# A change to a kernel

A Trainium2 kernel in Tile. Each change is traced through the code before it is run; then its result is given, and at the end why.

## The inputs

From the reference program:

~~~python
D_MODEL = 1024
BATCH = 1
SEQ = 256
DEPTH = 2
GRID_W = 64
CTX_LEN = 256
N_GROUPS = 4
GROUP_W = D_MODEL // 4
MIX_W = 4 * GROUP_W
SUB_W = GROUP_W // N_GROUPS
CHUNK = 128
POOL_WINDOWS = (2, 4, 8, 16)
MLA_HEADS = 4
QK_NOPE = 64
QK_ROPE = 32
V_HEAD = 64
QK_HEAD = QK_NOPE + QK_ROPE
Q_LORA = 3 * D_MODEL // 16
KV_LORA = D_MODEL // 8
ROPE_BASE = 10000.0
Q_BLOCK = 128
D_FF = 7 * D_MODEL // 2
N_EXPERTS = 8
TOP_K = 2
N_ADA = 6
EPS = 1e-6
N_DENSE = (DEPTH + 1) // 2
N_MOE = DEPTH // 2
OFF_A = 0
OFF_B = OFF_A + 2 * GROUP_W
OFF_CQ = OFF_B + GROUP_W
OFF_CKV = OFF_CQ + Q_LORA
OFF_CKR = OFF_CKV + KV_LORA
OFF_D = OFF_CKR + QK_ROPE
IN_W = OFF_D + GROUP_W
kernel_name = 'hybrid_parallel_groups_dit_block'
_drawn_inputs = setup_inputs
def setup_inputs(seed: int = 0) -> dict:
    key = jax.random.key(seed)
    ks = iter(jax.random.split(key, 40))
    def nrm(shape, scale):
        return jax.random.normal(next(ks), shape, jnp.float32) * scale
    def gain(shape, noise=0.02):
        return 1.0 + nrm(shape, noise)
    D = D_MODEL
    return {
        'x': nrm((BATCH, SEQ, D), 1.0),
        'c': nrm((BATCH, D), 1.0),
        'ctx': nrm((BATCH, CTX_LEN, D), 1.0),
        'c_ctx': nrm((D,), 1.0),
        'ada_w': nrm((DEPTH, D, N_ADA * D), 0.5 * D ** -0.5),
        'ada_b': nrm((DEPTH, N_ADA * D), 0.02),
        'norm1_g': gain((DEPTH, D)),
        'w_in': nrm((DEPTH, D, IN_W), D ** -0.5),
        'gmlp_norm_g': gain((DEPTH, GROUP_W)),
        'spatial_w': nrm((DEPTH, N_GROUPS, CHUNK, CHUNK), CHUNK ** -0.5),
        'spatial_b': gain((DEPTH, N_GROUPS, CHUNK)),
        'pool_w': nrm((DEPTH, N_GROUPS, SUB_W, SUB_W), SUB_W ** -0.5),
        'pool_scale': gain((DEPTH, GROUP_W), 0.1),
        'q_norm_g': gain((DEPTH, Q_LORA)),
        'w_uq': nrm((DEPTH, Q_LORA, MLA_HEADS * QK_HEAD), Q_LORA ** -0.5),
        'kv_norm_g': gain((DEPTH, KV_LORA)),
        'w_ukv': nrm((DEPTH, KV_LORA, MLA_HEADS * (QK_NOPE + V_HEAD)), KV_LORA ** -0.5),
        'qk_q_g': gain((DEPTH, QK_HEAD)),
        'qk_k_g': gain((DEPTH, QK_HEAD)),
        'fourier_w': nrm((DEPTH, GROUP_W, GROUP_W), GROUP_W ** -0.5),
        'w_out': nrm((DEPTH, MIX_W, D), MIX_W ** -0.5),
        'norm2_g': gain((DEPTH, D)),
        'ffn_w_gate': nrm((N_DENSE, D, D_FF), D ** -0.5),
        'ffn_w_up': nrm((N_DENSE, D, D_FF), D ** -0.5),
        'ffn_w_down': nrm((N_DENSE, D_FF, D), D_FF ** -0.5),
        'router_w': nrm((N_MOE, D, N_EXPERTS), D ** -0.5),
        'moe_w_gate': nrm((N_MOE, N_EXPERTS, D, D_FF), D ** -0.5),
        'moe_w_up': nrm((N_MOE, N_EXPERTS, D, D_FF), D ** -0.5),
        'moe_w_down': nrm((N_MOE, N_EXPERTS, D_FF, D), D_FF ** -0.5),
    }
def setup_inputs(seed=0):
    import zlib
    import numpy as np
    out = dict(_drawn_inputs(seed))
    spreads = {}
    factors = {'ctx': 5.045,
     'norm1_g': 4.306,
     'gmlp_norm_g': 8.0,
     'spatial_b': 8.0,
     'pool_scale': 2.672,
     'q_norm_g': 8.0,
     'kv_norm_g': 8.0,
     'qk_q_g': 8.0,
     'qk_k_g': 8.0,
     'norm2_g': 3.465}
    for name, (base, spread) in spreads.items():
        noise = np.random.default_rng([zlib.crc32(name.encode()), seed]).standard_normal(out[name].shape)
        drawn = base * np.exp(spread * noise) if base else spread * noise
        out[name] = jnp.asarray(drawn.astype(out[name].dtype))
    for name, factor in factors.items():
        out[name] = (out[name] * factor).astype(out[name].dtype)
    return out
~~~

## The kernel

This version passes the check below. Parts that the changes do not touch are left out, as marked.

~~~python
from contextlib import ExitStack
import numpy as np
import concourse.bass as bass
import concourse.bacc as bacc
import concourse.tile as tile
from concourse import mybir
from concourse.bass_utils import run_bass_kernel_spmd
F32 = mybir.dt.float32
F32R = mybir.dt.float32r
I32 = mybir.dt.int32
AF = mybir.ActivationFunctionType
ALU = mybir.AluOpType
AX = mybir.AxisListType
PSUM = bass.MemoryType.PSUM
D = 1024
T = 256
KT = 8
FF = 3584
NCH = 14
NE = 8
EPS = 1e-6
SCALE = 96 ** -0.5
_o = 0
CST = {}
# ... lines 25 to 28 left out
NCST = _o
_o = 0
PRS = {}
# ... lines 32 to 34 left out
NPRS = _o
_o = 0
PRB = {}
# ... lines 38 to 41 left out
NPRB = _o
def _consts():
    c = np.zeros((128, NCST), np.float32)
    def put(n, a):
        c[:, CST[n][0]:CST[n][1]] = a
# ... lines 47 to 60 left out
    col = np.tile(np.arange(64, dtype=np.float32), 4)
# ... lines 62 to 69 left out
    ic = np.zeros((2, 128, 256), np.float32)
    for g, w in enumerate((2, 4, 8, 16)):
        lo = np.clip(t - w // 2, 0, 256)
        hi = np.clip(t - w // 2 + w, 0, 256)
# ... lines 74 to 79 left out
def _pt(v):
    return v.reshape(-1, 128).T
def _layout(i):
# ... lines 83 to 87 left out
    for l in range(2):
        s = np.zeros((128, NPRS), np.float32)
        b = np.zeros((128, NPRB), np.float32)
        def ps(n, v):
            s[:, PRS[n][0]:PRS[n][0] + v.shape[1]] = v
        def pb(n, v):
            b[:v.shape[0], PRB[n][0]:PRB[n][0] + v.shape[1]] = v
# ... lines 95 to 128 left out
        for u in range(5):
            c5 = cat[:, :, u]
            if u < 3:
                wi[u] = c5.reshape(8, 128, 2, 128).transpose(1, 2, 0, 3).reshape(128, 2048)
            else:
                wi[u] = c5.transpose(1, 0, 2).reshape(128, 2048)
        a[f"win{l}"] = wi
        a[f"wcq{l}"] = w[:, 768:896].reshape(8, 128, 128).transpose(1, 0, 2).reshape(128, 1024)
        w = i["w_out"][l]
        if l == 0:
            w = w.reshape(8, 128, 4, 2, 128).transpose(2, 1, 3, 0, 4)
        else:
            w = w.reshape(4, 2, 128, 1024)[[3, 0, 1, 2]].transpose(0, 2, 1, 3)
        a[f"wout{l}"] = w.reshape(4, 128, 2048)
    a["ada0"] = i["ada_w"][0].reshape(8, 128, 24, 256).transpose(2, 1, 0, 3).reshape(24, 128, 2048)
    a["ada1"] = i["ada_w"][1].T.reshape(24, 2, 128, 1024).transpose(0, 2, 1, 3).reshape(24, 128, 2048)
    def units(g, u, d, fm):
        n = g.shape[0]
        o = np.empty((n, NCH, 3, 128, 2048), np.float32)
        for q, w in enumerate((g, u)):
            if fm:
                w = w.reshape(n, 8, 128, NCH, 2, 128).transpose(0, 3, 2, 4, 1, 5)
            else:
                w = w.reshape(n, 8, 128, NCH, 256).transpose(0, 3, 2, 1, 4)
            o[:, :, q] = w.reshape(n, NCH, 128, 2048)
        o[:, :, 2] = d.reshape(n, NCH, 2, 128, 1024).transpose(0, 1, 3, 2, 4).reshape(n, NCH, 128, 2048)
        return o.reshape(n * NCH * 3, 128, 2048)
    a["ffn"] = units(i["ffn_w_gate"], i["ffn_w_up"], i["ffn_w_down"], True)
    a["moe"] = units(i["moe_w_gate"][0], i["moe_w_up"][0], i["moe_w_down"][0], False)
    return {k: np.ascontiguousarray(v, dtype=np.float32) for k, v in a.items()}
MARKS = []
def MARK(nc, label):
    MARKS.append((nc.next_id(), label))
def build(tc, I, out):
    nc = tc.nc
    V, S, G, PE = nc.vector, nc.scalar, nc.gpsimd, nc.tensor
    mark = MARK
    def pool(name, side=None, **kw):
        if kw.get("space") != bass.MemoryType.DRAM:
            kw["reuse_waits"] = "tile"
        st = ExitStack()
        return st.enter_context(tc.tile_pool(name=name, side=side, **kw)), st.close
    per, per_close = pool("per", bufs=1, side="left")
# ... lines 172 to 174 left out
    def weights(name, nraw, nw):
        wps.append((*pool(name, bufs=2, side="left"), nraw, nw))
    def ring(kind):
        i = 2 if kind == "raw" else 3
        n = turns[kind] % sum(w[i] for w in wps)
        turns[kind] += 1
        for w in wps:
            if n < w[i]:
                return w[0], w[i]
            n -= w[i]
    more = []
    def raw_unit(src, n=2048):
        turns["unit"] += 1
        i = turns["unit"] % (len(more) + sum(w[2] for w in wps))
        if i < len(more):
            r = more[i]()
            if isinstance(r, list):
                for k, h in enumerate(r):
                    nc.sync.dma_start(h, src[:, k * 1024:k * 1024 + 1024])
                return r
        else:
            wp, bufs = ring("raw")
            r = wp.tile([128, n], F32, tag="raw", bufs=bufs, name="raw")
        nc.sync.dma_start(r, src)
        return r
    def split(r):
        wp, bufs = ring("split")
        hi = wp.tile([128, 1024], F32R, tag="wh", bufs=bufs, name="wh")
        S.activation(hi, r, AF.Copy)
        lo = wp.tile([128, 1024], F32R, tag="wl", bufs=bufs, name="wl")
        V.tensor_tensor(out=lo, in0=r, in1=hi.bitcast(F32), op=ALU.subtract)
        return hi, lo
    def halves(src, n=2048):
        r = raw_unit(src, n)
        return [split(h) for h in (r if isinstance(r, list) else [r[:, a:a + 1024] for a in range(0, n, 1024)])]
    def mm3(o, wh, wl, rh, rl, start, stop, **kw):
        PE.matmul(o, wh, rh, start=start, stop=False, **kw)
        PE.matmul(o, wh, rl, start=False, stop=False, **kw)
        PE.matmul(o, wl, rh, start=False, stop=stop, **kw)
    def hilo(hi, lo, src):
        S.activation(hi, src, AF.Copy)
        V.tensor_tensor(out=lo, in0=src, in1=hi.bitcast(F32), op=ALU.subtract)
    cst = per.tile([128, NCST], F32, name="cst")
    def C(n, a=0, b=None):
        lo, hi = CST[n]
        return cst[:, lo + a:hi if b is None else lo + b]
    cT = per.tile([128, 8, 2], F32, name="cT")
    xs = [per.tile([128, 8, 256], F32, name=f"x{s}") for s in range(2)]
    prs = [per.tile([128, NPRS], F32, name=f"prs{l}") for l in range(2)]
    prb = [None, None]
    early = CST["tri"][0]
    nc.sync.dma_start(cT, I["cT"])
    nc.sync.dma_start(cst[:, :early], I["cst"][:, :early])
    nc.sync.dma_start(prs[0], I["prs0"])
    def load_prb(l):
        prb[l] = per.tile([128, NPRB], F32, tag="prb", name=f"prb{l}")
        nc.sync.dma_start(prb[l], I[f"prb{l}"])
    def ps_(l, n, a=0, w=1):
        return prs[l][:, PRS[n][0] + a:PRS[n][0] + a + w]
    def pb_(l, n):
        return prb[l][:, PRB[n][0]:PRB[n][1]]
    ident = C("ident")
    ones = C("ones")
    ada = [per.tile([128, 48, 2], F32, name=f"ada{l}") for l in range(2)]
    c32 = per.tile([128, 8, 32], F32, name="c32")
    V.memset(c32, 0.0)
    S.activation(c32[:, :, 0:2], cT, AF.Silu)
    def adav(l, j, kt, s):
        return ada[l][:, j * 8 + kt, s:s + 1]
    a8, a8_close = pool("a8", bufs=7, side="right")
    tp, tp_close, tq_close = {}, None, None
    NB = {}
    def temps(name, **bufs):
        nonlocal tp_close, tq_close
        if tp_close is not None:
            tp_close()
            tq_close()
        tq, tq_close = pool(name + "q", bufs=1, side="right")
        tm, tp_close = pool(name, bufs=1, side="right")
        NB.update(bufs)
        tp.update({k: tq if k in ("t1", "t2") else tm for k in bufs})
    def t8(name, dt=F32R, shape=(128, 8, 256)):
        return a8.tile(list(shape), dt, tag="a8", name=name)
    def tt(tag, name, shape, dt=F32):
        return tp[tag].tile(list(shape), dt, tag=tag, bufs=NB[tag], name=name)
    def t4(name, shape=(128, 4, 256)):
        return tt("t4", name, shape)
    def t3(name):
        return tt("t3", name, (128, 2, 4, 96))
    def t2(name, shape=(128, 2, 256), dt=F32):
        return tt("t2", name, shape, dt)
    def t1(name, shape=(128, 256)):
        return tt("t1", name, shape)
    def ta(name, shape=(128, 256)):
        return tt("ta", name, shape)
    def tb(name, shape=(128, 512)):
        return TB(name, shape)
    adaw = {}
    aw = None
    def ada0_load(u, slot8):
        if not slot8:
            return raw_unit(I["ada0"][u]) if u < 20 else ada_raw(I["ada0"][u])
        r = aw if u > 7 else t8("adaw", F32, (128, 2048))
        nc.sync.dma_start(r, I["ada0"][u])
        return r
    def ada0_unit(u):
        mark(nc, f'ada0 {u}')
        r = adaw[u] if u in adaw else ada0_load(u, u % 2 == 0 and u < 20)
        ps = PS() if u < 8 else PW()
        for kt in range(8):
            j = kt % 4
            PE.matmul(ps[32 * j:32 * j + 32, :256], c32[:, kt, :], r[:, kt * 256:kt * 256 + 256],
                      start=kt < 4, stop=kt >= 4, tile_position=(0, 32 * j))
        sb = t1("adasb")
        S.activation(sb, ps[:, :256], AF.Copy)
        for m in range(2):
            PE.matmul(ps[:, 256 + 2 * m:258 + 2 * m], sb[:, m * 128:m * 128 + 128], C("sel", 0, 2), start=True, stop=True)
        V.tensor_tensor(out=ada[0][:, 2 * u:2 * u + 2, :], in0=ps[:, 256:260].rearrange("p (m i) -> p m i", m=2),
                        in1=ps_(0, "adab", 2 * u, 2)[:, :, None].to_broadcast([128, 2, 2]), op=ALU.add)
    def rstd(ss, n, dim):
        ms = sm.tile([128, 8], F32, tag="ms", name="ms")
        V.tensor_scalar(ms[:, :n], ss, 1.0 / dim, EPS, op0=ALU.mult, op1=ALU.add)
        r = sm.tile([128, 8], F32, tag="rs", bufs=12, name="rs")
        G.tensor_tensor(out=r[:, :n], in0=ms[:, :n], in1=C("neghalf", 0, n), op=ALU.pow)
        return r
    def stats(*ss):
        mark(nc, f'stats {ss}')
        n = len(ss)
        ps = PS()
        for kt in range(8):
            j = kt % 4
            for i, s in enumerate(ss):
                sq = t1("sq")
                S.activation(sq, xs[s][:, kt], AF.Square)
                PE.matmul(ps[32 * j:32 * j + 32, i * 256:i * 256 + 256], ones.to_broadcast([128, 32]), sq, start=kt < 4 and i == 0,
                          stop=kt >= 4 and i == n - 1, tile_position=(0, 32 * j), skip_group_check=True)
        sb = t2("ssb", (128, 512))
        S.activation(sb[:, :n * 256], ps[:, :n * 256], AF.Copy)
        pt = PS()
        for t in range(2 * n):
            PE.matmul(pt[:, t:t + 1], sb[:, t * 128:t * 128 + 128], C("sel", 0, 1), start=True, stop=True)
        r = rstd(pt[:, :2 * n], 2 * n, D)
        R = []
        for i in range(n):
            pr = PS()
            for t in range(2):
                PE.transpose(pr[:, t * 128:t * 128 + 128], r[:, 2 * i + t:2 * i + t + 1].to_broadcast([128, 128]), ident)
            R.append(tt("R", "R", (128, 256)))
            S.activation(R[i], pr[:, :256], AF.Copy)
        return R if n > 1 else R[0]
    def modulate(l, n, jsh, jsc, s, R, kts, hi, lo=None):
        mark(nc, f'mod {l}{n}{s}')
        a, w = kts[0], len(kts)
        g = sm.tile([128, 8], F32, tag="gs", bufs=6, name="gs")
        V.scalar_tensor_tensor(g[:, :w], ada[l][:, jsc * 8 + a:jsc * 8 + a + w, s], 1.0, ps_(l, n, a, w), op0=ALU.add,
                               op1=ALU.mult)
        for i, kt in enumerate(kts):
            t_ = t1("nm")
            V.scalar_tensor_tensor(t_, xs[s][:, kt], g[:, i:i + 1], R, op0=ALU.mult, op1=ALU.mult)
            sh = adav(l, jsh, kt, s)
            S.activation(hi[:, kt], t_, AF.Identity, bias=sh)
            if lo is not None:
                V.scalar_tensor_tensor(lo[:, kt], t_, sh, hi[:, kt].bitcast(F32), op0=ALU.add, op1=ALU.subtract)
    ALL = list(range(8))
    def fm(w, xhl, n=256, kts=range(8), ps=None):
        mark(nc, 'fm')
        ps = PW() if ps is None else ps
        last = len(xhl) - 1
        for kt in kts:
            a = slice(kt * 128, kt * 128 + 128)
            for i, (xh, xl) in enumerate(xhl):
                mm3(ps[:, i * n:i * n + n], w[0][:, a], w[1][:, a], xh[:, kt], xl[:, kt], kt == 0 and i == 0,
                    kt == 7 and i == last, skip_group_check=True)
        return ps
    def tm(ws, xhl):
        mark(nc, 'tm')
        pss = [PW() for _ in xhl]
        for hf in range(2):
            for (xh, xl), ps in zip(xhl, pss):
                for k in range(4):
                    kt = 4 * hf + k
                    a = slice(k * 256, k * 256 + 256)
                    for t in range(2):
                        q = slice(t * 128, t * 128 + 128)
                        mm3(ps[:, t * 256:t * 256 + 256], xh[:, kt, q], xl[:, kt, q], ws[hf][0][:, a], ws[hf][1][:, a],
                            kt == 0 and t == 0, kt == 7 and t == 1, skip_group_check=True)
        return pss
    class St:
        pass
    def kv_in(l, st, ps_ckv, ps_g1, c0):
        mark(nc, 'kv_in')
        st.ckvg = ta("ckvg")
# ... lines 367 to 381 left out
    def q_in1(l, st, ps_g1, c0):
        mark(nc, 'q_in1')
        st.cq1s = ta("cq1s", (64, 256))
        S.activation(st.cq1s, ps_g1[:64, c0:c0 + 256], AF.Square)
        st.cq1g = ta("cq1g", (64, 256))
        V.tensor_scalar(st.cq1g, ps_g1[:64, c0:c0 + 256], ps_(l, "qg", 1)[:64], None, op0=ALU.mult)
    def q_in0(l, st, ps_cq, c0):
        mark(nc, 'q_in0')
        sq = ta("cq0s")
        S.activation(sq, ps_cq[:, c0:c0 + 256], AF.Square)
        st.cq0g = ta("cq0g")
        S.activation(st.cq0g, ps_cq[:, c0:c0 + 256], AF.Copy, scale=ps_(l, "qg", 0))
        ss = PS()
        for t in range(2):
            PE.matmul(ss[:, t:t + 1], sq[:, t * 128:t * 128 + 128], ones, start=True, stop=False)
            PE.matmul(ss[:, t:t + 1], st.cq1s[:, t * 128:t * 128 + 128], ones[:64], start=False, stop=True)
        st.qr = rstd(ss[:, :2], 2, 192)
    def headnorm(z, g, rope):
# ... lines 400 to 402 left out
        ss = sm.tile([128, 8], F32, tag="hss", name="hss")
# ... lines 404 to 421 left out
    def head_t(z, name, scale=1.0):
        dst = t4(name, (96, 4, 256))
        for h2 in range(2):
            ps = PS()
            pv = ps.rearrange("p (h t) -> p h t", h=2)
            for h in range(2):
                for t in range(2):
                    PE.transpose(pv[:96, h, t * 128:t * 128 + 128], z[:, t, 2 * h2 + h, :], ident)
            S.activation(dst[:, 2 * h2:2 * h2 + 2, :], pv[:96], AF.Copy, scale=scale)
        return dst
    def kv_up(l, st, rope):
        mark(nc, 'kv_up')
        r, k = st.kr, st.k
        st.v = tt("v", "v", (128, 2, 256))
        for t in range(2):
            ps = PS()
            PE.matmul(ps, st.ckvg[:, t * 128:t * 128 + 128], pb_(l, "wukv"), start=True, stop=True)
            S.activation(k[:, t, :, :64], ps[:, :256].rearrange("p (h d) -> p h d", h=4), AF.Copy,
                         scale=r[:, t:t + 1])
            V.tensor_scalar(st.v[:, t, :], ps[:, 256:], r[:, t:t + 1], None, op0=ALU.mult)
        headnorm(k, pb_(l, "gk"), rope)
        st.kT = head_t(k, "kT")
    def q_up(l, st, rope):
        mark(nc, 'q_up')
        r = st.qr
        q = t3("q")
        for t in range(2):
            ps = PS()
            PE.matmul(ps[:, :384], st.cq0g[:, t * 128:t * 128 + 128], pb_(l, "wuq0"), start=True, stop=False)
            PE.matmul(ps[:, :384], st.cq1g[:, t * 128:t * 128 + 128], pb_(l, "wuq1")[:64], start=False, stop=True)
            S.activation(q[:, t].rearrange("p h d -> p (h d)"), ps[:, :384], AF.Copy, scale=r[:, t:t + 1])
        headnorm(q, pb_(l, "gq"), rope)
        st.qT = head_t(q, "qT", SCALE)
    def attend(st, keys):
        nk = 2 * len(keys)
        pts = {}
        def soft(h, t):
            mark(nc, 'attend')
            sc = PSC()
            for i, ks in enumerate(keys):
                PE.matmul(sc[:, i * 256:i * 256 + 256], st.qT[:, h, t * 128:t * 128 + 128], ks.kT[:, h, :],
                          start=True, stop=True)
            m = sm.tile([128, 3], F32, tag="mx", bufs=6, name="mx")
            V.tensor_reduce(out=m[:, 0:1], in_=sc[:, :nk * 128], axis=AX.X, op=ALU.max, negate=True)
            p = tb("p")
            S.activation(p[:, :nk * 128], sc[:, :nk * 128], AF.Exp, bias=m[:, 0:1], accum_out=m[:, 1:2])
            V.reciprocal(m[:, 2:3], m[:, 1:2])
            V.tensor_scalar(p[:, :nk * 128], p[:, :nk * 128], m[:, 2:3], None, op0=ALU.mult)
            tr = PTR()
            for k in range(nk):
                PE.transpose(tr[:, k * 128:k * 128 + 128], p[:, k * 128:k * 128 + 128], ident)
            pts[h] = tb("pt", (128, 4, 128))
            S.activation(pts[h][:, :nk], tr.rearrange("p (k q) -> p k q", k=4)[:, :nk], AF.Copy)
        def mix(pr, t):
            mark(nc, 'attend')
            o = PTR()
            for k in range(nk):
                v = keys[k // 2].v
                for j in range(2):
                    h = 2 * pr + j
                    PE.matmul(o[64 * j:64 * j + 64, :128], v[:, k % 2, h * 64:h * 64 + 64], pts[h][:, k, :],
                              start=k == 0, stop=k == nk - 1, tile_position=(0, 64 * j))
            q = slice(t * 128, t * 128 + 128)
            hilo(st.mh[:, 4 + pr, q], st.ml[:, 4 + pr, q], o[:, :128])
        steps = []
        for pr in range(2):
            for t in range(2):
                steps.append(lambda pr=pr, t=t: soft(2 * pr, t))
                steps.append(lambda pr=pr, t=t: (soft(2 * pr + 1, t), mix(pr, t)))
        return steps
    def merge(a, b):
        i = j = 0
        while i < len(a) or j < len(b):
            if j >= len(b) or (i < len(a) and i * len(b) <= j * len(a)):
                a[i]()
                i += 1
            else:
                b[j]()
                j += 1
    def gate_mix(l, st):
        mark(nc, 'gate_mix')
        ss = sm.tile([128, 2], F32, tag="vss", name="vss")
# ... lines 504 to 523 left out
    def pool_mix(l, st):
        mark(nc, 'pool_mix')
        z = st.z
        inv = C("invc").rearrange("p (b t) -> p b t", b=2)
        s2 = t2("s2", (128, 2, 272))
        s4 = t2("s4", (128, 2, 272))
        s8 = s2[:, 1]
        V.tensor_tensor(out=s2[:, :, 1:272], in0=z[:, :, 0:271], in1=z[:, :, 1:272], op=ALU.add)
        V.tensor_tensor(out=s4[:, :, 2:271], in0=s2[:, :, 1:270], in1=s2[:, :, 3:272], op=ALU.add)
        d = t2("df")
        V.tensor_tensor(out=d[:64, 0], in0=s2[:64, 0, 8:264], in1=inv[:64, 0], op=ALU.mult)
        V.tensor_tensor(out=d[64:, 0], in0=s4[64:, 0, 8:264], in1=inv[64:, 0], op=ALU.mult)
# ... lines 536 to 541 left out
        for b in range(2):
            ps = PS()
            PE.matmul(ps[:, :256], wpl[:, b, :], d[:, b], start=True, stop=True)
            sc = ps_(l, "pscale", b)
            S.activation(st.mh[:, 2 + b], ps[:, :256], AF.Copy, scale=sc)
            V.scalar_tensor_tensor(st.ml[:, 2 + b], ps[:, :256], sc, st.mh[:, 2 + b].bitcast(F32), op0=ALU.mult,
                                   op1=ALU.subtract)
    def fourier_in(st, pz):
        zd = st.zd = t2("zd")
        z0 = t1("z0")
        S.activation(z0, pz[:, :256], AF.Copy)
        V.tensor_tensor(out=zd[:, 0], in0=z0, in1=pz[:, 256:], op=ALU.add)
        V.tensor_tensor(out=zd[:, 1], in0=z0, in1=pz[:, 256:], op=ALU.subtract)
    def fourier_mix(l, st):
        mark(nc, 'fourier')
        cs = C("cs256").rearrange("p (t f) -> p t f", t=2)
        y = t2("fy")
        for b in range(2):
            ps = PS()
            for t in range(2):
                PE.matmul(ps[:, t * 256:t * 256 + 256], st.zd[:, t, b * 128:b * 128 + 128], cs[:, t, :], start=True, stop=True)
            a = t2("fa", (128, 2, 128, 2))
            S.activation(a, ps.rearrange("p (r c j) -> p c j r", r=2, c=2), AF.Copy)
            p2 = PS()
            PE.matmul(p2[:, :256], C("c64"), a[:, 0].rearrange("p j r -> p (j r)"), start=True, stop=False)
            PE.matmul(p2[:, :256], C("s64"), a[:, 1].rearrange("p j r -> p (j r)"), start=False, stop=True)
            V.tensor_copy(y[:, b], p2[:, :256])
        wf = pb_(l, "wf").rearrange("p (k d) -> p k d", k=2)
        for b in range(2):
            ps = PS()
            for k in range(2):
                PE.matmul(ps[:, :256], wf[:, k, b * 128:b * 128 + 128], y[:, k], start=k == 0, stop=k == 1)
            hilo(st.mh[:, 6 + b], st.ml[:, 6 + b], ps[:, :256])
    def wout(l, s, st):
        def step(u):
            mark(nc, f'wout {l}{s}')
            for m, w in enumerate(halves(I[f"wout{l}"][u])):
                d = 2 * u + m
                ps = PW()
                for kt in KORD:
                    a = slice(kt * 128, kt * 128 + 128)
                    mm3(ps[:, :256], w[0][:, a], w[1][:, a], st.mh[:, kt], st.ml[:, kt], kt == KORD[0], kt == KORD[-1])
                x = xs[s][:, d]
                V.scalar_tensor_tensor(x, ps[:, :256], adav(l, 2, d, s), x, op0=ALU.mult, op1=ALU.add)
        return [lambda u=u: step(u) for u in range(4)]
    KORD = [6, 7, 0, 1, 2, 3, 4, 5]
    def u_out(st, b, ps, c0):
        mark(nc, 'u_out')
        if b == 0:
            st.u = t2("u")
        S.activation(st.u[:, b], ps[:, c0:c0 + 256], AF.Gelu_apprx_tanh)
    def v_out(st, ps):
        mark(nc, 'v_out')
        st.va = t2("va")
        S.activation(st.va.rearrange("p t f -> p (t f)"), ps, AF.Gelu_apprx_tanh)
    def z_out(st, b, ps, c0):
        mark(nc, 'z_out')
        if b == 0:
            st.z = t2("z", (128, 2, 272))
            V.memset(st.z[:, :, 0:8], 0.0)
            V.memset(st.z[:, :, 264:272], 0.0)
        V.tensor_copy(st.z[:, b, 8:264], ps[:, c0:c0 + 256])
    def new_mix(st):
        st.mh, st.ml = t8("mh"), t8("ml")
    NPRE = 3
    temps("tp0", t4=3, t3=3, t2=8, t1=4, ta=6, tb=3, v=2, R=2)
    TB = lambda name, shape: tt("tb", name, shape)
    weights("w0", 3, 3)
    pb, pb_close = pool("pb", bufs=2, space=PSUM)
    pq, pq_close = pool("pq0", bufs=1, space=PSUM)
    PB = lambda: pb.tile([128, 512], F32, tag="b", name="b")
    turn = [0]
    def PS():
        turn[0] += 1
        return PB() if turn[0] % 5 > 2 else pq.tile([128, 512], F32, tag="b0", bufs=3, name="b0")
    PSC = PTR = lambda: PS()
    PW = lambda: pq.tile([128, 512], F32, tag="w", bufs=3, name="w")
    x_, c_ = St(), St()
    for s in (0, 1):
        nc.sync.dma_start(xs[s], I["xT"][s])
    for u in (0, 4):
        adaw[u] = ada0_load(u, True)
    rw0 = t8("rw0", F32, (128, 2048))
    nc.sync.dma_start(rw0, I["win0"][0])
    adaw[1] = ada0_load(1, True)
    for u in (5, 2, 6):
        adaw[u] = ada0_load(u, False)
    R = stats(0, 1)
    ada0_unit(0)
    ada0_unit(4)
    xhl = [(t8("xh0"), t8("xl0")), (t8("xh1"), t8("xl1"))]
    for a in range(4):
        if a:
            ada0_unit(a)
            ada0_unit(4 + a)
        for s in (1, 0):
            modulate(0, "n1g", 0, 1, s, R[s], [2 * a, 2 * a + 1], *xhl[s])
        if a == 0:
            ws = [split(rw0[:, 0:1024]), split(rw0[:, 1024:2048])]
            pckv, pg1 = PW(), PW()
        fm(ws[0], xhl, kts=[2 * a, 2 * a + 1], ps=pckv)
        fm(ws[1], xhl, kts=[2 * a, 2 * a + 1], ps=pg1)
    nc.sync.dma_start(cst[:, early:], I["cst"][:, early:])
    load_prb(0)
    def w0_u():
        for b, w in enumerate(halves(I["win0"][1])):
            ps = fm(w, xhl)
            u_out(x_, b, ps, 0)
            u_out(c_, b, ps, 256)
    def w0_v():
        pv = tm(halves(I["win0"][3]), xhl)
        v_out(x_, pv[0])
        v_out(c_, pv[1])
    def w0_z():
        pz = [fm(w, xhl) for w in halves(I["win0"][2])]
        for st, c0 in ((x_, 0), (c_, 256)):
            for b in range(2):
                z_out(st, b, pz[b], c0)
    def w0_d():
        pd = tm(halves(I["win0"][4]), xhl)
        fourier_in(x_, pd[0])
        fourier_in(c_, pd[1])
    kv_in(0, c_, pckv, pg1, 256)
    kv_in(0, x_, pckv, pg1, 0)
    kv_up(0, c_, False)
    for st, c0 in ((x_, 0), (c_, 256)):
        q_in1(0, st, pg1, c0)
    pcq = fm(halves(I["wcq0"], 1024)[0], xhl)
    kv_up(0, x_, True)
    q_in0(0, x_, pcq, 0)
    q_in0(0, c_, pcq, 256)
    q_up(0, x_, True)
    aw = t8("aw", F32, (128, 2048))
    new_mix(x_)
    ada0s = lambda *us: lambda: [ada0_unit(u) for u in us]
    merge(attend(x_, [x_, c_]),
          [w0_u, ada0s(8, 9), w0_v, ada0s(10, 11), lambda: gate_mix(0, x_), w0_d, ada0s(12, 13),
           lambda: fourier_mix(0, x_), w0_z, ada0s(14, 15), lambda: pool_mix(0, x_), ada0s(16, 17, 18, 19)])
    new_mix(c_)
    q_up(0, c_, False)
    merge([lambda: fourier_mix(0, c_), lambda: gate_mix(0, c_), lambda: pool_mix(0, c_)] + wout(0, 0, x_),
          attend(c_, [c_]))
    fhl = (t8("fh"), t8("fl"))
    modulate(0, "n2g", 3, 4, 0, stats(0), ALL, *fhl)
    for f in wout(0, 1, c_):
        f()
    PS = PB
    pq_close()
    temps("tp1", t4=3, t3=2, t2=6, t1=3, ta=5, v=2, R=1)
    rx, rx_close = pool("rx", bufs=1, side="left")
    def ada_raw(src):
        r = rx.tile([128, 2048], F32, tag="rx", bufs=1, name="rx")
        nc.sync.dma_start(r, src)
        return r
    nc.sync.dma_start(prs[1], I["prs1"])
    pq, pq_close = pool("pq1", bufs=1, space=PSUM)
    PW = lambda: pq.tile([128, 512], F32, tag="gu", bufs=2, name="gu")
    fp, fp_close = pool("fp", bufs=2, side="right")
    cb = t8("cb", F32, (128, 2, 1024))
    def cast_c():
        for i in range(2):
            for k4 in range(2):
                ps = PS()
                for k in range(4):
                    PE.transpose(ps[:, k * 128:k * 128 + 128],
                                 c32[:, k4 * 4 + k, i:i + 1].to_broadcast([128, 128]), ident)
                S.activation(cb[:, i, k4 * 512:k4 * 512 + 512], ps, AF.Copy)
    def ada1_unit(u):
        mark(nc, f'ada1 {u}')
        r = (raw_unit if u > 15 else ada_raw)(I["ada1"][u]).rearrange("p (m k) -> p m k", m=2)
        n = 2 if u < 8 else 1
        for m in range(2):
            for i in range(n):
                j = r[:, m] if n == 1 else t4("junk", (128, 1024))
                V.scalar_tensor_tensor(j, r[:, m], 1.0, cb[:, i], op0=ALU.mult, op1=ALU.mult,
                                       accum_out=ada[1][:, 2 * u + m, i:i + 1])
        a = ada[1][:, 2 * u:2 * u + 2, :n]
        V.tensor_tensor(out=a, in0=a, in1=ps_(1, "adab", 2 * u, 2)[:, :, None].to_broadcast([128, 2, n]), op=ALU.add)
    def ffn(s, fhl, extra):
        fh, fl = fhl
        acc = [pq.tile([128, 512], F32, tag=f"acc{i}", name=f"acc{i}") for i in range(4)]
        def down(c, hh, hl):
            mark(nc, f'fdown {c}')
            for m, wd in enumerate(halves(I["ffn"][3 * c + 2])):
                for d in range(8):
                    a = slice(d * 128, d * 128 + 128)
                    o = acc[d // 2][:, (d % 2) * 256:(d % 2) * 256 + 256]
                    last = c == NCH - 1 and m == 1
                    first = c == 0 and m == 0 and d % 2 == 0
                    mm3(o, wd[0][:, a], wd[1][:, a], hh[m], hl[m], first, last and d % 2 == 1,
                        skip_group_check=True)
        prev = None
        for c in range(NCH):
            for f in extra.get(c, []):
                f()
            mark(nc, f'ffn {s} {c}')
            rg = raw_unit(I["ffn"][3 * c])
            mark(nc, f'ffn {s} {c}')
            ru = raw_unit(I["ffn"][3 * c + 1])
            hh, hl = [], []
            for m in range(2):
                ps = pq.tile([128, 512], F32, tag="gu", bufs=2, name="gu")
                for q, r in enumerate((rg, ru)):
                    w = split(r[:, m * 1024:m * 1024 + 1024])
                    for kt in range(8):
                        a = slice(kt * 128, kt * 128 + 128)
                        mm3(ps[:, q * 256:q * 256 + 256], w[0][:, a], w[1][:, a], fh[:, kt], fl[:, kt], kt == 0, kt == 7)
                g = fp.tile([128, 256], F32, tag="sg", name="sg")
                S.activation(g, ps[:, :256], AF.Silu)
                V.tensor_tensor(out=g, in0=g, in1=ps[:, 256:], op=ALU.mult)
                hh.append(fp.tile([128, 256], F32R, tag="hh", bufs=3, name="hh"))
                hl.append(fp.tile([128, 256], F32R, tag="hl", bufs=3, name="hl"))
# ... lines 754 to 763 left out
    def norm2_c():
        fc.extend((t8("fh"), t8("fl")))
        modulate(0, "n2g", 3, 4, 1, stats(1), ALL, *fc)
    ex0 = {c: [] for c in range(NCH)}
    ex0[2].append(norm2_c)
    ex0[0].append(cast_c)
    for u in range(4):
        ex0[1 + u].append(lambda u=u: ada0_unit(20 + u))
    for u in range(8):
        ex0[3 + u].append(lambda u=u: ada1_unit(u))
    ffn(0, fhl, ex0)
    load_prb(1)
    x1, c1 = St(), St()
    xhl = []
    def l1_norm():
        xhl.append((t8("xh"), t8("xl")))
        modulate(1, "n1g", 0, 1, 0, stats(0), ALL, *xhl[0])
    def l1_kv():
        new_mix(x1)
        ws = halves(I["win1"][0])
        pckv, pg1 = fm(ws[0], xhl), fm(ws[1], xhl)
        kv_in(1, x1, pckv, pg1, 0)
        q_in1(1, x1, pg1, 0)
        kv_up(1, x1, True)
    def l1_q():
        pcq = fm(halves(I["wcq1"], 1024)[0], xhl)
        q_in0(1, x1, pcq, 0)
        q_up(1, x1, True)
    def l1_f():
        fourier_in(x1, tm(halves(I["win1"][4]), xhl)[0])
        fourier_mix(1, x1)
    def l1_u():
        for b, w in enumerate(halves(I["win1"][1])):
            u_out(x1, b, fm(w, xhl), 0)
    def l1_v():
        v_out(x1, tm(halves(I["win1"][3]), xhl)[0])
        gate_mix(1, x1)
    def l1_z():
        for b, w in enumerate(halves(I["win1"][2])):
            z_out(x1, b, fm(w, xhl), 0)
        pool_mix(1, x1)
# ... lines 805 to 807 left out
    for u in range(8, 24):
        ex1[u - 10 if u > 15 else u - 8].append(lambda u=u: ada1_unit(u))
    ffn(1, tuple(fc), ex1)
    fp_close()
# ... lines 812 to 815 left out
    TB = lambda name, shape: te.tile(list(shape), F32, tag="tb", name=name)
    pq, pq_close = pool("pq2", bufs=1, space=PSUM)
    turn = [0]
    PSC = lambda: pq.tile([128, 512], F32, tag="s", bufs=2, name="s")
    PTR = lambda: pq.tile([128, 512], F32, tag="t", bufs=2, name="t")
    def PS():
        turn[0] += 1
        return PSC() if turn[0] % 2 else PTR()
    chain = PS
    fturn = [0]
    def fill():
        fturn[0] += 1
        i = fturn[0] % 4
        return pq.tile([128, 512], F32, tag=f"acc{i}", name=f"acc{i}")
    PW = fill
    def filler(f):
        def run():
            nonlocal PS
            PS = fill
            f()
            PS = chain
        return run
    chl = [tuple(t8(n, F32R, (128, 8, 258)) for n in ("xh", "xl"))]
    mark(nc, 'mod c')
    ch, cl = chl[0]
    gc = sm.tile([128, 8], F32, tag="gc", bufs=1, name="gc")
    V.scalar_tensor_tensor(gc, ada[1][:, 8:16, 1], 1.0, ps_(1, "n1g", 0, 8), op0=ALU.add, op1=ALU.mult)
    hilo(ch[:, :, 256:258], cl[:, :, 256:258], ada[1][:, 0:8, 1:2].to_broadcast([128, 8, 2]))
    for kt in range(8):
# ... lines 845 to 851 left out
    PW = chain
    pg1, pckv = fm(ws[1], chl, 258), fm(ws[0], chl, 258)
    PW = fill
    cc = [t1("cc") for _ in range(2)]
    for b, (ps, a, z) in enumerate(((pckv, 0, 128), (pg1, 64, 96))):
        V.tensor_tensor(out=cc[b][a:z], in0=ps[a:z, :256], in1=Rc[a:z], op=ALU.mult)
        V.tensor_scalar(cc[b][a:z], cc[b][a:z], ps[a:z, 256:257], None, op0=ALU.add)
    kv_in(1, c1, *cc, 0)
    filler(l1_u)()
    kv_up(1, c1, False)
    filler(l1_v)()
    filler(l1_z)()
    wacc = []
    wraw = {}
    def wout1(u, m, kt):
        mark(nc, 'wout1')
        if not wacc:
            wacc.extend(pq.tile([128, 512], F32, tag=f"acc{i}", name=f"acc{i}") for i in range(4))
        if m == 0:
            wraw[u] = raw_unit(I["wout1"][u])
        w = split(wraw[u][:, m * 1024:m * 1024 + 1024])
        for d in range(8):
            a = slice(d * 128, d * 128 + 128)
            mm3(wacc[d // 2][:, (d % 2) * 256:(d % 2) * 256 + 256], w[0][:, a], w[1][:, a], x1.mh[:, kt],
                x1.ml[:, kt], kt == 6 and d % 2 == 0, kt == 5 and d % 2 == 1, skip_group_check=True)
    def masks(gm, slots):
        for t in range(2):
            for i, sl in enumerate(slots):
                j = V.tensor_scalar(gm[:, t, i], C("iota"), sl[t], None, op0=ALU.is_equal)
        return j.ins
    g2 = sm.tile([128, 8], F32, tag="g2", bufs=1, name="g2")
    V.scalar_tensor_tensor(g2, ada[1][:, 32:40, 0], 1.0, ps_(1, "n2g", 0, 8), op0=ALU.add, op1=ALU.mult)
    rw = pb_(1, "rw").rearrange("p (k e) -> p k e", k=8)
    V.tensor_tensor(out=c32[:, :, 0:8], in0=rw, in1=g2[:, :, None].to_broadcast([128, 8, 8]), op=ALU.mult)
    shrow = [prb[1][:, k4 * 512:k4 * 512 + 512] for k4 in range(2)]
    for k4 in range(2):
        ps = fill()
# ... lines 889 to 891 left out
    ps = fill()
    for kt in range(8):
        PE.matmul(ps[:, 0:8], adav(1, 3, kt, 0).to_broadcast([128, 128]), rw[:, kt], start=kt == 0, stop=kt == 7)
    shl = sm.tile([128, 8], F32, tag="shl", bufs=1, name="shl")
    V.tensor_copy(shl, ps[:, 0:8])
    spares = [t8("spare", F32, (128, 2048)) for _ in range(NPRE)]
    old = lambda: xs[1].rearrange("p k t -> p (k t)")
    old2 = lambda: prb[1][:, 1024:3072]
    old3 = lambda: [C("cs256", 0, 1024), prb[1][:, 0:1024]]
    first = {}
    for i in range(NPRE + 1):
        first[i] = old() if i == 2 else spares[i - (i > 2)]
        nc.sync.dma_start(first[i], I["moe"][i])
    merge(attend(x1, [x1, c1]), [lambda u=u, m=m, k=k: wout1(u, m, k) for u, m, k in
                                 ((0, 0, 6), (0, 1, 7), (1, 0, 0), (1, 1, 1), (2, 0, 2), (2, 1, 3), (3, 0, 4))])
    wout1(3, 1, 5)
    PW = PS
# ... lines 909 to 911 left out
    mark(nc, 'router')
    hT = t8("hT", F32)
    NHT, HP = 3, 1
    ps = PS()
    for d in range(8):
# ... lines 917 to 924 left out
        o = ps[32 * j:32 * j + 32]
        PE.matmul(o[:, :256], ones.to_broadcast([128, 32]), sq, start=d < 4, stop=False, tile_position=(0, 32 * j),
                  skip_group_check=True)
        PE.matmul(o[:, 256:], c32[:, d, :], x, start=False, stop=d >= 4, tile_position=(0, 32 * j),
                  skip_group_check=True)
    sb = t2("ssb", (128, 512))
    sbi = S.activation(sb, ps, AF.Copy).ins
    ps = PS()
    for t in range(2):
        PE.matmul(ps[:, t:t + 1], sb[:, t * 128:t * 128 + 128], C("sel", 0, 1), start=True, stop=True)
    R = rstd(ps[:, :2], 2, D)
# ... lines 936 to 942 left out
    rt = sm.tile([128, 2, 24], F32, bufs=1, name="rt")
    L = sm.tile([128, 2, 8], F32, tag="L", bufs=1, name="L")
# ... lines 945 to 955 left out
    sel, gate, slot = rt[:, :, 0:8], rt[:, :, 8:16], rt[:, :, 16:24]
    selr = sm.tile([128, 2, 8], F32, tag="selr", bufs=1, name="selr")
    V.tensor_reduce(out=sel, in_=gt, axis=AX.X, op=ALU.add)
    V.tensor_scalar(selr, sel, 1.5, None, op0=ALU.is_lt)
    pp = PS()
    PE.matmul(pp[:, 0:16], C("tri"), selr.rearrange("p t e -> p (t e)"), start=True, stop=False)
    PE.matmul(pp[:, 8:16], ones.to_broadcast([128, 128]), selr[:, 0], start=False, stop=True)
    V.tensor_scalar(slot, selr, -1e4, 1e4, op0=ALU.mult, op1=ALU.add)
    V.tensor_tensor(out=slot, in0=slot, in1=pp[:, :16].rearrange("p (t e) -> p t e", t=2), op=ALU.add)
    gm0 = t2("gm", (128, 2, 2, 128), F32R)
    last_mask = masks(gm0, [[slot[:, t, e:e + 1] for t in range(2)] for e in range(2)])
    ht = [t8("ht", F32R, (128, 2, 1024)) for _ in range(2)]
    for t in range(2):
        for k4 in range(2):
# ... lines 970 to 972 left out
            a = slice(k4 * 512, k4 * 512 + 512)
            h = t2("h", (128, 512))
            if t == HP:
                S.activation(h, ps, AF.Copy, scale=R[:, t:t + 1])
                G.tensor_tensor(out=h, in0=h, in1=shrow[k4], op=ALU.add)
            else:
                V.scalar_tensor_tensor(h, ps, R[:, t:t + 1], shrow[k4], op0=ALU.mult, op1=ALU.add)
            S.activation(ht[0][:, t, a], h, AF.Copy)
            V.tensor_tensor(out=ht[1][:, t, a], in0=h, in1=ht[0][:, t, a].bitcast(F32), op=ALU.subtract)
    with tc.issue_after(last_mask):
        mxl = sm.tile([128, 2, 4], F32, tag="mxl", bufs=1, name="mxl")
# ... lines 984 to 990 left out
        cnt = sm.tile([128, 2], F32, tag="cnt", bufs=1, name="cnt")
        cnti = sm.tile([128, 2], I32, tag="cnti", bufs=1, name="cnti")
# ... lines 993 to 1001 left out
    def PS():
        turn[0] += 1
        return pq.tile([128, 512], F32, tag="b" if turn[0] % 2 else "tr", bufs=2, name="b")
    def prep(experts, gm=None):
        mark(nc, 'prep')
        n = len(experts)
        sts = [St() for _ in experts]
        if gm is None:
            gm = t2("gm", (128, 2, n, 128), F32R)
            masks(gm, [sl for sl, _ in experts])
        tok = [t8(f"e{p}", F32R, (128, 8, n, 128)) for p in range(2)]
        for k2 in range(4):
            for p in range(2):
# ... lines 1015 to 1021 left out
                if p == 0:
                    S.activation(o, ps[:, :n * 256], AF.Copy)
                else:
                    V.tensor_copy(o, ps[:, :n * 256])
        for i, st in enumerate(sts):
            st.e = [t[:, :, i] for t in tok]
        gT = t2("gT", (128, n, 256), F32R)
        for i, (st, (_, gates)) in enumerate(zip(sts, experts)):
            st.gT = gT[:, i]
            st.g = sm.tile([128, 1], F32, tag="sg", name="sg")
# ... lines 1032 to 1040 left out
    def moe_unit(i):
        if not isinstance(i, int):
            return halves(I["moe"][bass.ds(i, 1)].rearrange("a p f -> p (a f)"))
        if i in first:
            r = first[i]
            return [split(r[:, a:a + 1024]) for a in (0, 1024)]
        return halves(I["moe"][i])
    def swiglu(st, base, extra, last=False):
        eh, el = st.e
        yd = [pq.tile([128, 512], F32, tag=f"yd{i}", name=f"yd{i}") for i in range(2)]
        def down(c, g):
            mark(nc, f'edown {c}')
            pt = pq.tile([128, 512], F32, tag="tr", bufs=2, name="tr")
            for m in range(2):
                PE.transpose(pt[:, m * 128:m * 128 + 128], g[:, m * 128:m * 128 + 128], ident)
            hhl = t2("hhl", (128, 2, 256), F32R)
            hh, hl = hhl[:, 0], hhl[:, 1]
            hilo(hh, hl, pt[:, :256])
            i = base(c * 3 + 2)
            if last and c == NCH - 1:
                wp, bufs = ring("raw")
                rl = wp.tile([128, 2048], F32, tag="raw", bufs=bufs, name="raw")
                wds = []
                for m in range(2):
                    a = slice(m * 1024, m * 1024 + 1024)
                    nc.sync.dma_start(rl[:, a], I["moe"][i][:, a])
                    wds.append(split(rl[:, a]))
            else:
                wds = moe_unit(i)
            mq = [(m, q) for m in range(2) for q in range(2)]
            for m, q in mq if c < NCH - 1 else sorted(mq, key=lambda i: i[1]):
                wd = wds[m]
                a = slice(q * 512, q * 512 + 512)
                h = slice(m * 128, m * 128 + 128)
                mm3(yd[q], hh[:, h], hl[:, h], wd[0][:, a], wd[1][:, a], c == 0 and m == 0, c == NCH - 1 and m == 1)
        prev = None
        for c in range(NCH):
# ... lines 1078 to 1080 left out
            ps = pq.tile([128, 512], F32, tag="gu", bufs=2, name="gu")
            for q in range(2):
                for hf, w in enumerate(moe_unit(base(c * 3 + q))):
                    for k in range(4):
                        kt = 4 * hf + k
# ... lines 1086 to 1093 left out
        down(NCH - 1, prev)
        st.y = t8("y", F32R, (128, 2, 1024))
        for q in range(2):
            a = slice(q * 512, q * 512 + 512)
            S.activation(st.y[:, 0, a], yd[q], AF.Copy, scale=st.g)
            V.scalar_tensor_tensor(st.y[:, 1, a], yd[q], st.g, st.y[:, 0, a].bitcast(F32), op0=ALU.mult, op1=ALU.subtract)
    def scatter(st, last=False):
        mark(nc, 'scatter')
        for d2 in range(4):
# ... lines 1103 to 1112 left out
            if last:
                a = slice(2 * d2, 2 * d2 + 2)
                nc.sync.dma_start(out[:, a], xs[0][:, a])
    sts = {}
    def prep_e(*es, gm=None):
        ss = prep([([slot[:, t, e:e + 1] for t in range(2)], [gate[:, t, e:e + 1] for t in range(2)]) for e in es], gm)
        sts.update(zip(es, ss))
    prep_e(0, 1, gm=gm0)
    for e in range(NE):
        extra = {}
        if e:
            extra[1] = [lambda: scatter(sts[e - 1])]
        if e % 2 and e + 1 < NE:
            extra[9] = [lambda: prep_e(e + 1, e + 2)]
        more[:] = [old] + [lambda r=r: r for r in spares[:NPRE if e == 0 else 1]] + [old2, old3]
        if e == 0:
            turns["unit"] = len(more) - 1
            turns["split"] = turns["raw"] = 0
        swiglu(sts[e], lambda i: e * NCH * 3 + i, extra, e == NE - 1)
    scatter(sts[NE - 1], True)
    over = nc.values_load(cnti[0:1, 0:1], min_val=0, max_val=256)
    with tc.If(over > 128):
        rr = sm.tile([128, 8, 4], F32, tag="rr", bufs=1, name="rr")
# ... lines 1136 to 1138 left out
        rd = dr.tile([8, 128, 4], F32, name="rd")
        nc.sync.dma_start(rd.rearrange("e p c -> p e c"), rr)
        with tc.For_i(0, NE, 1) as ei:
            re = sm.tile([128, 4], F32, tag="re", bufs=2, name="re")
            nc.sync.dma_start(re, rd[bass.ds(ei, 1)].rearrange("a p c -> p (a c)"))
            st, = prep([([re[:, 0:1], re[:, 1:2]], [re[:, 2:3], re[:, 3:4]])])
            swiglu(st, lambda i: ei * (NCH * 3) + i, {})
            scatter(st)
        nc.sync.dma_start(out, xs[0])
    dr_close()
    pq_close()
# ... lines 1150 to 1155 left out
def kernel(**inputs):
    inputs = {k: np.asarray(v) for k, v in inputs.items()}
    arrays = _layout(inputs)
    nc = bacc.Bacc("TRN2", target_bir_lowering=False, num_devices=1)
    I = {}
    for k, a in arrays.items():
        I[k] = nc.dram_tensor(f"in_{k}", a.shape, F32, kind="ExternalInput").ap()
    out = nc.dram_tensor("out_0", (128, 8, 256), F32, kind="ExternalOutput").ap()
# ... lines 1164 to 1169 left out
~~~

## The check

Each version is built for the chip and then run in the instruction-level simulator with its race detector on. The run must end, and the outputs must be finite and agree with the reference within bounds. A version can fail by a data race, a semaphore race, a deadlock, NaN or inf, wrong values, a read of memory that it has not written, or a refusal by the build. The simulator fills memory that was never written with NaN and refuses most reads of bytes that still belong to an earlier tile. Tile gives a tile its slot at its first write; tiles of one tag take their slots in the order in which the code first writes them, while other ready work may be reordered; a deadlock over slots is found when the kernel is built.

## Change 1, to the kernel above

~~~diff
--- before.py
+++ after.py
@@ -271,19 +271,27 @@
         return TB(name, shape)
     adaw = {}
     aw = None
-    def ada0_load(u, slot8):
-        if not slot8:
-            return raw_unit(I["ada0"][u]) if u < 20 else ada_raw(I["ada0"][u])
-        r = aw if u > 7 else t8("adaw", F32, (128, 2048))
-        nc.sync.dma_start(r, I["ada0"][u])
-        return r
+    def ada0_load(u, tiles=None):
+        if tiles is None:
+            if u < 20:
+                tiles = [raw_unit(I["ada0"][u])] if u < 8 or u % 2 else [aw]
+            else:
+                tiles = [ada_raw(I["ada0"][u])]
+            load = u > 7 and u < 20 and u % 2 == 0
+        else:
+            load = True
+        n = 2048 // len(tiles)
+        if load:
+            for i, t in enumerate(tiles):
+                nc.sync.dma_start(t, I["ada0"][u][:, i * n:i * n + n])
+        return [t[:, a:a + 256] for t in tiles for a in range(0, n, 256)]
     def ada0_unit(u):
         mark(nc, f'ada0 {u}')
-        r = adaw[u] if u in adaw else ada0_load(u, u % 2 == 0 and u < 20)
+        r = adaw[u] if u in adaw else ada0_load(u)
         ps = PS() if u < 8 else PW()
         for kt in range(8):
             j = kt % 4
-            PE.matmul(ps[32 * j:32 * j + 32, :256], c32[:, kt, :], r[:, kt * 256:kt * 256 + 256],
+            PE.matmul(ps[32 * j:32 * j + 32, :256], c32[:, kt, :], r[kt],
                       start=kt < 4, stop=kt >= 4, tile_position=(0, 32 * j))
         sb = t1("adasb")
         S.activation(sb, ps[:, :256], AF.Copy)
@@ -619,13 +627,16 @@
     x_, c_ = St(), St()
     for s in (0, 1):
         nc.sync.dma_start(xs[s], I["xT"][s])
-    for u in (0, 4):
-        adaw[u] = ada0_load(u, True)
+    big = lambda: [t8("adaw", F32, (128, 2048))]
+    adaw[0] = ada0_load(0, big())
+    adaw[4] = ada0_load(4, big())
     rw0 = t8("rw0", F32, (128, 2048))
     nc.sync.dma_start(rw0, I["win0"][0])
-    adaw[1] = ada0_load(1, True)
+    adaw[1] = ada0_load(1, [t4("adaw", (128, 1024)) for _ in range(2)])
     for u in (5, 2, 6):
-        adaw[u] = ada0_load(u, False)
+        adaw[u] = ada0_load(u)
+    adaw[3] = ada0_load(3, [t2("adaw", (128, 512)) for _ in range(4)])
+    adaw[7] = ada0_load(7, [t2("adaw", (128, 512)) for _ in range(4)])
     R = stats(0, 1)
     ada0_unit(0)
     ada0_unit(4)
~~~

### Trace

1. The diff, hunk by hunk.
 - `ada0_load(u, tiles=None)`: takes a list of tiles, DMAs `n = 2048 // len(tiles)` columns of `I["ada0"][u]` into each, and returns eight 256-column views. Tags: raw, rx, a8, t4, t2.
 - `ada0_unit`: the matmul's moving operand becomes `r[kt]`, and the fallback becomes `ada0_load(u)`.
 - Prologue: units 0 and 4 stay in a8 tiles. Unit 1 moves from a8 to two t4 tiles. Units 5, 2 and 6 stay in raw.
 - Prologue, added: units 3 and 7 are loaded before `stats(0, 1)`, each into four t2 tiles of (128, 512). They were raw loads inside `ada0_unit` before.

2. Which path does each unit take in the new `ada0_load`?
 - u=5, 2, 6: `tiles` is None, u<20 and u<8, so `[raw_unit(...)]`. `load` is False because u > 7 fails, and `raw_unit` issues the DMA.
 - u=8: `[aw]`, `load` True, one DMA of 2048 columns.
 - u=9: odd, so `raw_unit`, `load` False.
 - u=18: `[aw]`, `load` True.
 - u=20: `[ada_raw(...)]`, and `u < 20` makes `load` False. `ada_raw` issues its own DMA.
 No unit is left unloaded or loaded twice. `aw` is set by `aw = t8("aw", ...)` before the merge that first calls unit 8.

3. Do the views cover the right bytes? With one tile, n=2048 and `range(0, 2048, 256)` gives 8 views, with view kt at column kt*256. With two t4 tiles, n=1024: tile 0 gives kt 0..3 and tile 1 gives kt 4..7. With four t2 tiles, n=512: kt 0 and 1 come from tile 0, and kt 6 and 7 from tile 3, whose source is columns 1536..2047. Each view is [128, 256] F32 in SBUF, the same operand shape and dtype as the old slice. The values are right and the operand is a legal matmul input.

4. Could `raw_unit` return a list here, which would break `t[:, a:a + 256]`? `more = []` holds until the MoE loop fills it, so it returns one tile for all ada0 units. Closed.

5. Tag a8 has bufs=7. Before the change the prologue wrote adaw0, adaw4, rw0 and adaw1, then xh0, xl0, xh1, xl1: eight tiles. Now there are seven: adaw0, adaw4, rw0, xh0, xl0, xh1, xl1. All fit without waiting. `aw` and `mh` follow after units 0 and 4 and the split of rw0 release their slots. The pressure drops.

6. Tag t4 has `t4=3`. The two adaw tiles of 1024 F32 are 4096 B each, equal to the (128, 4, 256) default, so the slot does not grow. The next t4 tiles printed are kT and qT from `head_t`, and the readers of the two adaw tiles are the matmuls of `ada0_unit(1)`, in trip a=1 ahead of `kv_up`. One slot stays free throughout. No wait here depends on a later t4 user.

7. Tag t2 has `t2=8`, slot size 2*272*4 = 2176 B. A (128, 512) F32 tile is 2048 B, so the size is unchanged. First writes in code order:
 - adaw[3]: tiles 1, 2, 3, 4, written by the DMAs in `ada0_load(3, ...)`.
 - adaw[7]: tiles 5, 6, 7, 8, written by the DMAs in `ada0_load(7, ...)`.
 - `stats(0, 1)`: `sb = t2("ssb", (128, 512))`, first written by `S.activation(sb[:, :n * 256], ps[:, :n * 256], AF.Copy)`. This is tile 9.
 No t2 tile is written earlier, so all eight slots are taken and ssb needs one released. Tile 9 cannot overtake tiles 5 to 8, since tiles of one tag are first written in code order.

8. Which instruction releases the first slot? Tile 1 holds kt 0 and 1 of unit 3. Its only readers are `PE.matmul(ps[...], c32[:, kt, :], r[kt], ...)` with kt 0 and 1 in `ada0_unit(3)`. Tiles 5 to 8 are released only by `ada0_unit(7)`. Both stand in trip a=3 of the loop, after `stats`.

9. Can the matmuls of `ada0_unit(3)` be moved ahead of ssb? Their SBUF inputs would allow it: c32 comes from the Silu, and adaw[3] from DMA. The output tile is `ps = PS()`, so the PSUM tags must be counted. `PS` gives tag b when `turn % 5 > 2`, else tag b0 with bufs=3:
 - turn 1, b0: `ps` of stats.
 - turn 2, b0: `pt` of stats.
 - turns 3 and 4, b: the two `pr` tiles.
 - turn 5, b0: unit 0. Turn 6, b0: unit 4.
 - turn 7, b0: unit 1. Turn 8, b: unit 5.
 - turn 9, b: unit 2. Turn 10, b0: unit 6.
 - turn 11, b0: unit 3. Turn 12, b0: unit 7.

10. The first write of `pt` is `PE.matmul(pt[:, t:t + 1], sb[:, t * 128:t * 128 + 128], C("sel", 0, 1), ...)`, which reads ssb. Unit 3's tile is a later tile of b0, so it may be first written only after pt. The chain reads:
 - ssb waits for a t2 slot.
 - The earliest slot waits for unit 3's matmuls.
 - Unit 3's matmuls write a b0 tile ordered after pt.
 - pt's first write waits for ssb.
 The chain closes on itself. For unit 7, turn 12 is also b0, so releasing through tiles 5 to 8 meets the same order.

11. Does some other t2 release break the cycle? The eight owners are exactly the adaw pieces, and none has a reader outside units 3 and 7. In plain program order the outcome is the same: `stats` stands ahead of both units on TensorE. Reordering of other ready work, such as the Square activations, changes no slot owner.

12. Was the old code free of this? There, units 3 and 7 went through `raw_unit` inside `ada0_unit`, and ssb was the first t2 tile written. The cycle comes from the added lines alone.

13. Remaining places. The raw ring now sees only units 5, 2 and 6 before win0, and units 3 and 7 no longer take turns, which shifts the ring phase but leaves raw tiles released by their splits. The DMA slices with 512 contiguous columns raise no access question. SBUF totals do not grow, since bufs and tile maxima are unchanged.

14. Weighing: values, shapes and loads check out. The one fault is the slot cycle on tag t2 against the order of b0. It does not depend on timing and is met while the schedule is made, before any simulation. The forecast is a deadlock over slots found at build.

Verdict before the run: it deadlocks (chance of passing: 5 in 100).

### Result

The version deadlocked.

~~~text
DeadlockException: Deadlock detected!
Tile ssb_177 (needed by I-178, InstActivation from kernel.py::320) is waiting for a slot of tag 't2' of pool 'tp0q' (bufs=8); all of that tag's slots are held by adaw_111, adaw_112, adaw_113, adaw_114, adaw_119, adaw_120, adaw_121, adaw_122.
Tile raw_610 (needed by I-611, InstDMACopy from kernel.py::198) is waiting for a slot of tag 'raw' (without tag= or offset=, a tile's tag is its name) of pool 'w0' (bufs=3); all of that tag's slots are held by raw_105, raw_107, raw_109.
Tile prb1_5568 (needed by I-5569, InstDMACopy from kernel.py::231) is waiting for a slot of tag 'prb' of pool 'per' (bufs=1); all of that tag's slots are held by prb0_525.
If the tiles on a line above must be live at the same time, raise bufs= for their tag or give some of them another tag.
  line 1175, in kernel: with tile.TileContext(nc) as tc:
~~~

## Trying a fix

Steps 7 to 10 found this fault. The message's `ssb_177` waits for one of the 8 slots of `t2`, held by `adaw_111` to `adaw_114` (unit 3) and `adaw_119` to `adaw_122` (unit 7). Moving three pieces of unit 7 to the still unused tag `tb` keeps both early loads.

~~~diff
--- before.py
+++ after.py
@@ -637,5 +637,5 @@
         adaw[u] = ada0_load(u)
     adaw[3] = ada0_load(3, [t2("adaw", (128, 512)) for _ in range(4)])
-    adaw[7] = ada0_load(7, [t2("adaw", (128, 512)) for _ in range(4)])
+    adaw[7] = ada0_load(7, [tb("adaw") for _ in range(3)] + [t2("adaw", (128, 512))])
     R = stats(0, 1)
     ada0_unit(0)
~~~

Five pieces now hold `t2`, so `ssb` takes a sixth slot and `pt` can be written. The three `tb` tiles of 2048 B fill that tag's 3 slots without enlarging them. The first printed later user is `p` in `attend`, behind `ada0_unit(7)`, whose matmuls release them. The raw wait for units 5, 2 and 6 should clear with `stats`. A hidden second fault is the remaining risk, and a small one. Chance of passing: 92 in 100.

The patched version passed the check.

The run confirms that five pieces of `adaw` in `t2` leave a slot for `ssb` and that no second fault was hidden; the patched version was not run on a chip. It cures the fault: both units are still loaded before `stats(0, 1)`, and no part of the change is given up. The three `tb` slots are held until `ada0_unit(7)`, ahead of their first printed later user, `p`.

## Why change 1 failed

The deciding rule comes from the check's own statement and the code: a tag's tiles are first written in code order, and a slot is held until its tile's last access, here its last reader. When loads are hoisted ahead of a routine, the routine may wait for a slot that the hoisted tiles hold only if the readers that release it do not themselves wait for the routine. Before the change, `ssb` was the first `t2` tile written, and units 3 and 7 went through raw tiles inside `ada0_unit`, after `stats`.

On a chip. The build stops while the instructions are being ordered, so no program exists and nothing reaches a chip.

The trace in hindsight. Steps 7 to 10 decided it, and their recounts hold.

Step 13 is false in two places. "leaves raw tiles released by their splits" is wrong for units 5, 2 and 6: the matmuls in `ada0_unit` read them directly. "before win0" is wrong too: the next raw load in code order is `wcq0`, since the first `win0` unit went to `rw0` in an a8 tile.

The failing build bears out that reordering does not free a `t2` slot early here.

To carry over. When loads are hoisted ahead of a routine into its own rotating tag, count the live tiles plus the routine's own. If they exceed the tag's slots, check whether readers that free enough slots can run before the routine's write that needs one, including the slot order of their PSUM outputs.
